# A change to a kernel

A Trainium2 kernel in Tile for eight cores. Each change is traced through the code before it is run; then its result is given, and at the end why.

## The inputs

From the reference program:

~~~python
D_MODEL = 1024
BATCH = 1
SEQ = 512
DEPTH = 1
PLE_DIM = 256
EPS = 1e-6
GLA_HEADS = 4
GLA_DK = D_MODEL // 2 // GLA_HEADS
GLA_DV = D_MODEL // GLA_HEADS
GLA_RANK = 16
GLA_TAU = 16.0
GLA_CHUNK = 64
GLA_QK_W = GLA_HEADS * GLA_DK
GLA_V_W = GLA_HEADS * GLA_DV
ATT_GROUPS = ((128, 1), (512, 4), (2048, 16))
ATT_HEADS_PER_GROUP = 4
ATT_HEAD_DIM = 128
N_ATT_GROUPS = len(ATT_GROUPS)
N_ATT_HEADS = N_ATT_GROUPS * ATT_HEADS_PER_GROUP
ATT_W = ATT_HEADS_PER_GROUP * ATT_HEAD_DIM
ATT_BLOCK = 128
REL_BUCKETS = 32
REL_MAX_DIST = 2048
D_FF = 4 * D_MODEL
NEG_INF = -1e30
SPLIT_SIZES = (GLA_QK_W, GLA_QK_W, GLA_V_W, GLA_V_W, GLA_RANK,
               N_ATT_GROUPS * 3 * ATT_W, 2 * D_MODEL)
IN_COLS = sum(SPLIT_SIZES)
kernel_name = "hybrid_gla_dilated_attn_gated_block"
_drawn_inputs = setup_float32
def setup_float32(seed: int = 0) -> dict:
    key = jax.random.key(0)
    ks = jax.random.split(key, 20)
    def nrm(k, shape, scale):
        return jax.random.normal(k, shape, jnp.float32) * scale
    return {
        "x": nrm(ks[0], (BATCH, SEQ, D_MODEL), 1.0),
        "p": nrm(ks[1], (DEPTH, BATCH, SEQ, PLE_DIM), 1.0),
        "ln1": 1.0 + nrm(ks[2], (DEPTH, D_MODEL), 0.02),
        "w_in": nrm(ks[3], (DEPTH, D_MODEL, IN_COLS), D_MODEL ** -0.5),
        "w_a2": nrm(ks[4], (DEPTH, GLA_RANK, GLA_QK_W), GLA_RANK ** -0.5),
        "b_a": nrm(ks[5], (DEPTH, GLA_QK_W), 0.1),
        "gla_gn": 1.0 + nrm(ks[6], (DEPTH, GLA_V_W), 0.02),
        "w_o_gla": nrm(ks[7], (DEPTH, GLA_V_W, D_MODEL), GLA_V_W ** -0.5),
        "w_o_attn": nrm(ks[8], (DEPTH, ATT_W, D_MODEL), ATT_W ** -0.5),
        "w_out": nrm(ks[9], (DEPTH, D_MODEL, D_MODEL), D_MODEL ** -0.5),
        "ln2": 1.0 + nrm(ks[10], (DEPTH, D_MODEL), 0.02),
        "w_mlp1": nrm(ks[11], (DEPTH, D_MODEL, D_FF), D_MODEL ** -0.5),
        "w_mlp2": nrm(ks[12], (DEPTH, D_FF, D_MODEL), D_FF ** -0.5),
        "ln3": 1.0 + nrm(ks[13], (DEPTH, D_MODEL), 0.02),
        "w_pp": nrm(ks[14], (DEPTH, PLE_DIM, D_MODEL), PLE_DIM ** -0.5),
        "w_pg": nrm(ks[15], (DEPTH, D_MODEL, D_MODEL), D_MODEL ** -0.5),
        "rel_bias": nrm(ks[16], (REL_BUCKETS, N_ATT_HEADS), 0.5),
        "ln_f": 1.0 + nrm(ks[17], (D_MODEL,), 0.02),
    }
def setup_float32(seed=0):
    import zlib
    import numpy as np
    out = dict(_drawn_inputs(seed))
    spreads = {}
    factors = {'ln1': 4.029,
     'b_a': 3.896,
     'gla_gn': 8.0,
     'ln2': 12.282,
     'ln3': 200.0,
     'ln_f': 23.689,
     'rel_bias': 2.988,
     'p': 8.0,
     'w_pp': 8.0,
     'w_pg': 8.0}
    for name, (base, spread) in spreads.items():
        noise = np.random.default_rng([zlib.crc32(name.encode()), seed]).standard_normal(out[name].shape)
        drawn = base * np.exp(spread * noise) if base else spread * noise
        out[name] = __import__('jax').numpy.asarray(drawn.astype(out[name].dtype))
    for name, factor in factors.items():
        out[name] = (out[name] * factor).astype(out[name].dtype)
    return out
def setup_inputs():
    return {k: jnp.asarray(v).astype(jnp.bfloat16) for k, v in setup_float32(0).items()}
~~~

## The kernel

This version passes the check below. Parts that the changes do not touch are left out, as marked.

~~~python
from contextlib import ExitStack
import numpy as np
import ml_dtypes
from concourse import mybir, bass
BF = mybir.dt.bfloat16
F32 = mybir.dt.float32
AF = mybir.ActivationFunctionType
ALU = mybir.AluOpType
AX = mybir.AxisListType
EPS = 1e-6
NEG = -1e30
GROUPS = [list(range(8))]
def input_shard_spec():
    c = ("core_a", "core_b", "hbm")
    return {"w_mlp1": (None, None, c), "w_mlp2": (None, c, None)}
def _bucket(n):
    max_exact = 16
    nf = np.maximum(n, 1).astype(np.float32)
    large = max_exact + (np.log(nf / max_exact) / np.log(2048 / max_exact) * 16).astype(np.int32)
    large = np.minimum(large, 31)
    return np.where(n < max_exact, n, large).astype(np.int32)
def _bf(a):
    return np.asarray(a, dtype=np.float32).astype(ml_dtypes.bfloat16)
def _onehot_table():
    oh = np.zeros((33, 3, 384), np.float32)
    m = np.arange(384)
    delta = 255 - m
    for g in range(3):
        if g == 0:
            ok = (delta >= 0) & (delta <= 128)
            dist = np.maximum(delta, 0)
        elif g == 1:
            ok = (delta >= 0) & (delta <= 128)
            dist = np.maximum(delta, 0) * 4
        else:
            ok = (delta >= 0) & (delta <= 127) & (delta % 4 == 0)
            dist = np.maximum(delta, 0) * 4
        b = _bucket(dist)
        for i in range(384):
            if ok[i]:
                oh[b[i], g, i] = 1.0
            else:
                oh[32, g, i] = NEG
    return oh.reshape(33, 3 * 384)
def _perms():
    pm = np.zeros((128, 5, 128), np.float32)
    for r in range(4):
        for mcol in range(128):
            i = mcol % 32
            pm[127 - (4 * i + r), r, mcol] = 1.0
    for mcol in range(128):
        pm[127 - mcol, 4, mcol] = 1.0
    return pm.reshape(128, 640)
def kernel(tc, ins, outs):
    nc = tc.nc
    pid = nc.partition_id()
    h = pid % 4
    c_id = nc.inline_tensor(_bf(np.eye(128, dtype=np.float32)))
    c_pm = nc.inline_tensor(_bf(_perms()))
    c_oh = nc.inline_tensor(_bf(_onehot_table()))
    cm = np.zeros((128, 64), np.float32)
    for a in range(128):
        cm[a, (a % 64):] = 1.0
    c_mask = nc.inline_tensor(_bf(cm))
    ET = mybir.EngineType
    ENGS = {ET.SP, ET.Pool, ET.PE, ET.DVE, ET.Activation}
    with tc.sbuf_pool(name="sb", bufs=1) as sb, tc.sbuf_pool(name="wk", bufs=2) as wk, \
            tc.psum_pool(name="ps", bufs=8) as psp, tc.manual_schedule(engines=ENGS):
        def bank(dt=F32, shape=(128, 512)):
            return psp.tile(list(shape), dt, name="bank", tag="bank")
        class Acc:
            def __init__(self):
                self.first = None
            def mm(self, out, lhsT, rhs, stop=True, **kw):
                i = nc.tensor.matmul(out, lhsT, rhs, start=self.first is None, stop=stop, skip_group_check=True, **kw)
                if self.first is None:
                    self.first = i
                return i
        pre_pool = ExitStack()
        pp = pre_pool.enter_context(tc.sbuf_pool(name="pre", bufs=1))
        xt = [pp.tile([128, 1024], BF, name=f"xt{T}") for T in range(4)]
        ident = sb.tile([128, 128], BF, name="ident")
        lnv = sb.tile([24, 128], BF, name="lnv")
        oh = pp.tile([33, 1152], BF, name="oh")
        tab = pp.tile([33, 12], BF, name="tab")
        nc.vector.memset(tab[:], 1.0)
        def load_x(T):
            nc.sync.dma_start(out=xt[T][:], in_=ins["x"][0, 128 * T:128 * T + 128, :])
        def load_ln(i, src):
            nc.sync.dma_start(out=lnv[8 * i:8 * i + 8, :], in_=src.rearrange("(k p) -> k p", p=128))
        load_x(0)
        nc.sync.dma_start(out=ident[:], in_=c_id[:])
        load_ln(0, ins["ln1"][0])
        load_x(1)
        load_x(2)
        load_x(3)
        onesb = sb.tile([128, 128], BF, name="onesb")
        nc.vector.memset(onesb[:], 1.0)
        zz = sb.tile([128, 512], BF, name="zz")
        nc.vector.memset(zz[:], 0.0)
        eps = sb.tile([128, 1], F32, name="eps")
        nc.vector.memset(eps[:], EPS)
        ones32 = sb.tile([128, 128], F32, name="ones32")
        nc.vector.memset(ones32[:], 1.0)
        mhalf = sb.tile([128, 4], F32, name="mhalf")
        nc.vector.memset(mhalf[:], -0.5)
        sendO = sb.tile([128, 8, 2, 64], BF, name="sendO")
        sendG = sb.tile([128, 8, 4, 64], BF, name="sendG")
        def warm(n, width=512):
            wb = bank()
            for _ in range(n):
                nc.tensor.matmul(wb[:, 0:width], zz[:, 0:128], zz[:, 0:width], start=True, stop=True)
        nc.scalar.preload_act_table_set("natural_log_exp_and_others")
        tc.mark_branch_hint_location("arms", hint=pid // 4, engines=[ET.PE])
        warm(6)
        ss = sb.tile([128, 4], F32, name="ss")
        rs = sb.tile([128, 4], F32, name="rs")
        hT = pp.tile([128, 8, 512], BF, name="hT")
        identf = sb.tile([128, 128], F32, name="identf")
        lnT = sb.tile([128, 24], F32, name="lnT")
        def square(T, eng):
            junk = pp.tile([128, 1024], BF, name="junk", bufs=2)
            if eng == 0:
                return nc.scalar.activation(out=junk[:], in_=xt[T][:], func=AF.Square, accum_out=ss[:, T:T + 1])
            else:
                return nc.vector.scalar_tensor_tensor(out=junk[:], in0=xt[T][:], scalar=1.0, in1=xt[T][:],
                                               op0=ALU.mult, op1=ALU.mult, accum_out=ss[:, T:T + 1])
        def half(hb):
            pts = [bank(BF, (128, 4, 256)), bank(BF, (128, 4, 256))]
            for Tl in range(2):
                T = 2 * hb + Tl
                for k in range(8):
                    nc.tensor.transpose(pts[k // 4][:, k % 4, 128 * Tl:128 * Tl + 128], xt[T][:, 128 * k:128 * k + 128], ident[:])
            nc.vector.tensor_tensor(out=hT[:, 0:4, 256 * hb:256 * hb + 256], in0=pts[0][:],
                                    in1=lnT[:, 0:4].unsqueeze(2).broadcast_to([128, 4, 256]), op=ALU.mult)
            for k in range(4):
                ev = nc.scalar.activation(out=hT[:, 4 + k, 256 * hb:256 * hb + 256], in_=pts[1][:, k], func=AF.Copy,
                                          scale=lnT[:, 4 + k:5 + k])
            return ev
        negr = sb.tile([1, 128], BF, name="negr")
        nc.vector.memset(negr[:], NEG)
        ind0 = sb.tile([1, 128], BF, name="ind0")
        nc.vector.memset(ind0[:], 0.0)
        nc.vector.memset(ind0[:, 0:32], 1.0)
        rsb = pp.tile([128, 512], F32, name="rsb")
        def diagonals(vals, name):
            vh = wk.tile([128, 4], BF, name=name + "h", tag="vh", bufs=2)
            nc.vector.tensor_copy(out=vh[:], in_=vals[:])
            vl = wk.tile([128, 4], F32, name=name + "l", tag="vl", bufs=2)
            nc.vector.tensor_tensor(out=vl[:], in0=vals[:], in1=vh[:], op=ALU.subtract)
            dgs = []
            for part in (vals, vl):
                dg = wk.tile([128, 4, 128], BF, name=name, tag="dg", bufs=4)
                for T in range(4):
                    if part is vl and T < 2:
                        nc.scalar.activation(out=dg[:, T], in_=ident[:], func=AF.Copy, scale=vl[:, T:T + 1])
                    else:
                        nc.vector.tensor_scalar(out=dg[:, T], in0=ident[:], scalar1=part[:, T:T + 1], scalar2=None, op0=ALU.mult)
                dgs.append(dg)
            return dgs
        def spread_mm(dgs):
            bc = bank(F32, (128, 4, 128))
            for i, dg in enumerate(dgs):
                nc.tensor.matmul(bc[:], onesb[:], dg[:], start=i == 0, stop=i == 1)
            return bc
        def spread(vals, name):
            return spread_mm(diagonals(vals, name))
        def prefix():
            lnp = bank(BF, (128, 32))
            nc.tensor.transpose(lnp[:, 0:8], lnv[0:8, :], ident[0:8, 0:8])
            nc.vector.tensor_copy(out=lnT[:, 0:8], in_=lnp[:, 0:8])
            square(0, 0)
            square(1, 1)
            half(0)
            half(1)
            warm(5)
        def statistics(rest=True):
            square(2, 0)
            if rest:
                square(3, 1)
            nc.scalar.activation(out=rs[:], in_=ss[:], func=AF.Ln, scale=1.0 / 1024, bias=eps[:])
            nc.scalar.activation(out=rs[:], in_=rs[:], func=AF.Exp, scale=-0.5)
        nc.gpsimd.tensor_copy(out=identf[:], in_=ident[:])
        def spread_rs():
            bc = spread(rs, "dgr")
            nc.vector.tensor_copy(out=rsb[:], in_=bc[:].rearrange("p a b -> p (a b)"))
        wi = ins["w_in"][0].rearrange("(k p) n -> p k n", p=128)
        def proj_d(w, c0, width=128):
            ps = bank()
            for k in range(8):
                nc.tensor.matmul(ps[0:width, :], w[:, k, c0:c0 + width], hT[:, k, :], start=k == 0, stop=k == 7)
            return ps
        def wtile(name, shape):
            return sb.tile(shape, BF, name=name)
        def load(t, src, a0, a1, step=2):
            for a in range(a0, a1, step):
                nc.sync.dma_start(out=t[:, a:a + step], in_=src[:, a:a + step])
        def rows(nm):
            return ins[nm][0].rearrange("(k p) n -> p k n", p=128)
# ... lines 200 to 202 left out
        xo = sb.tile([64, 1024], BF, name="xo")
        po = sb.tile([64, 256], BF, name="po")
        def late_loads():
            nc.sync.dma_start(out=xo[:], in_=ins["x"][0][bass.ds(pid * 64, 64), :])
            nc.sync.dma_start(out=po[:], in_=ins["p"][0, 0][bass.ds(pid * 64, 64), :])
            load_ln(1, ins["ln2"][0])
            load_ln(2, ins["ln3"][0])
            load(wpp, rows("w_pp"), 0, 2)
            load(woa, rows("w_o_attn"), 0, 4)
            load(wog, rows("w_o_gla"), 0, 8)
            load(wout, rows("w_out"), 0, 6)
        def later_loads():
            load(wout, rows("w_out"), 6, 8)
            load(w1, rows("w_mlp1"), 0, 8, 4)
        prefix()
        recvG = sb.tile([128, 8, 4, 64], BF, name="recvG")
        recvO = sb.tile([128, 8, 2, 64], BF, name="recvO")
        pieces = [(0, 2), (2, 5), (5, 8)]
        sendX = [sb.tile([128, b - a, 64], BF, name=f"sendX{a}") for a, b in pieces]
        recvX = [sb.tile([128, 8, b - a, 64], BF, name=f"recvX{a}") for a, b in pieces]
# ... lines 223 to 225 left out
        with tc.If(pid >= 4, preferred_fallthrough_block=True, label="arms") as cmp:
            with tc.sbuf_pool(name="att", bufs=1) as ab:
                nc.sync.dma_start(out=tab[0:32, :], in_=ins["rel_bias"][:, :])
                nc.sync.dma_start(out=oh[:], in_=c_oh[:])
                hold = ab.tile([1, 8], F32, name="hold")
                nc.vector.memset(hold[:], 0.0)
                gps = []
                grow = ab.tile([12, 1152], BF, name="grow")
                scr = nc.dram_tensor("scr", [12, 1152], BF)
                sap = scr[:]
                wp = {}
                R = ab.tile([128, 512], BF, name="R")
                pm = ab.tile([128, 640], BF, name="pm")
                wv12 = ab.tile([128, 8, 2, 128], BF, name="wv12")
                order = [(0, 0), (0, 1), (1, 0), (1, 1), (2, 0), (2, 1), (0, 2), (1, 2), (2, 2)]
                def load_w(n0, n1):
                    for g, j in order[n0:n1]:
# ... lines 243 to 245 left out
                        else:
                            t = ab.tile([128, 8, 128], BF, name=f"w{g}{j}")
# ... lines 248 to 275 left out
                def qk(g, j):
                    ps = proj_d(wp[g, j], 0)
                    return ps
                def qk_out(g, j, ps):
                    t = ab.tile([128, 512], BF, name=f"p{g}{j}")
                    if j == 0:
                        nc.vector.scalar_tensor_tensor(out=t[:], in0=ps[:], scalar=128 ** -0.5, in1=rsb[:], op0=ALU.mult, op1=ALU.mult)
                        qT[g] = t
                    else:
                        nc.vector.tensor_tensor(out=t[:], in0=ps[:], in1=rsb[:], op=ALU.mult)
                        kT[g] = t
                statistics(False)
# ... lines 288 to 297 left out
                rsr = ab.tile([128, 4], F32, name="rsr")
                nc.vector.tensor_copy(out=rsr[:], in_=rsrp[:])
                PT = ab.tile([128, 4, 4, 128], BF, name="PT")
                negm = ab.tile([128, 4], F32, name="negm")
                Z = ab.tile([128, 4], F32, name="Z")
                Ps = []
                def scores(r):
                    S = bank()
# ... lines 306 to 319 left out
                    P = ab.tile([128, 512], BF, name="P", tag="P", bufs=4)
                    nc.scalar.activation(out=P[:], in_=S[:], func=AF.Exp, bias=negm[:, r:r + 1], accum_out=Z[:, r:r + 1])
                    Ps.append(P)
                def ptrans(r):
                    ptp = bank(BF, (128, 4, 128))
                    for c in range(4):
                        nc.tensor.transpose(ptp[:, c], Ps[r][:, 128 * c:128 * c + 128], ident[:])
                    if r % 2 == 0:
                        nc.vector.tensor_copy(out=PT[:, :, r, :], in_=ptp[:])
                    else:
                        nc.scalar.copy(out=PT[:, :, r, :], in_=ptp[:])
                V0 = ab.tile([128, 4, 128], BF, name="V0")
                V12 = ab.tile([128, 4, 2, 128], BF, name="V12")
# ... lines 333 to 344 left out
                rz = ab.tile([128, 4], F32, name="rz")
                rzb = ab.tile([128, 4, 128], F32, name="rzb")
# ... lines 347 to 381 left out
        with cmp.Else():
            with tc.sbuf_pool(name="gla", bufs=1) as ab:
                wq = ab.tile([128, 8, 128], BF, name="wq")
                nc.sync.dma_start(out=wq[:], in_=wi[:, :, bass.ds(h * 128, 128)])
                wa = ab.tile([128, 8, 32], BF, name="wa")
                nc.gpsimd.memset(wa[:], 0.0)
                nc.sync.dma_start(out=wa[:, :, 0:16], in_=wi[:, :, 3072:3088])
                wa2 = ab.tile([128, 128], BF, name="wa2")
# ... lines 390 to 392 left out
                wk_ = ab.tile([128, 8, 128], BF, name="wkk")
                nc.sync.dma_start(out=wk_[:], in_=wi[:, :, bass.ds(h * 128 + 512, 128)])
                ba = ab.tile([128, 1], BF, name="ba")
                nc.gpsimd.dma_start(out=ba[:], in_=ins["b_a"][0][bass.ds(h * 128, 128)].unsqueeze(1))
                cmask = ab.tile([128, 64], BF, name="cmask")
                nc.sync.dma_start(out=cmask[:], in_=c_mask[:])
                wv = ab.tile([128, 8, 256], BF, name="wv")
                nc.sync.dma_start(out=wv[:], in_=wi[:, :, bass.ds(h * 256 + 1024, 256)])
                wr = ab.tile([128, 8, 256], BF, name="wr")
                nc.sync.dma_start(out=wr[:], in_=wi[:, :, bass.ds(h * 256 + 2048, 256)])
                gn = ab.tile([128, 2], BF, name="gn")
                nc.gpsimd.dma_start(out=gn[:], in_=ins["gla_gn"][0][bass.ds(h * 256, 256)].rearrange("(s p) -> p s", p=128))
                wg = []
                for i in range(2):
                    t = ab.tile([128, 8, 256], BF, name=f"wg{i}")
# ... lines 408 to 410 left out
                baf = ab.tile([128, 1], F32, name="baf")
                nc.gpsimd.tensor_copy(out=baf[:], in_=ba[:])
                gnh = ab.tile([128, 2], F32, name="gnh")
                nc.gpsimd.tensor_scalar(out=gnh[:], in0=gn[:], scalar1=0.5, scalar2=1.0, op0=ALU.mult, op1=ALU.mult)
                seg = ab.tile([128, 512], F32, name="seg")
                nc.gpsimd.memset(seg[:], 1.0)
                nc.gpsimd.memset(seg[:, ::64], 0.0)
                ATs = ab.tile([128, 4, 128], BF, name="ATs")
                nc.gpsimd.memset(ATs[:], 0.0)
                koP = ab.tile([128, 2, 4, 128], BF, name="koP")
# ... lines 421 to 428 left out
                haT = ab.tile([128, 512], BF, name="haT")
                nc.vector.tensor_tensor(out=haT[:], in0=psa[:], in1=rsb[:], op=ALU.mult)
                psk = proj_d(wk_, 0)
                qn = ab.tile([128, 512], F32, name="qn")
# ... lines 433 to 435 left out
                v = ab.tile([128, 4, 256], BF, name="v")
                vps = []
                for T2 in range(2):
                    ps = bank(F32, (128, 2, 256))
                    acc = Acc()
                    for j in range(2):
                        T = 2 * T2 + j
                        for k in range(8):
                            acc.mm(ps[:, j], hT[:, k, 128 * T:128 * T + 128], wv[:, k, :], stop=k == 7)
                    vps.append(ps)
                def v_out(T):
                    nc.scalar.activation(out=v[:, T], in_=vps[T // 2][:, T % 2], func=AF.Copy, scale=rs[:, T:T + 1])
                t1 = ab.tile([128, 512], F32, name="t1")
                nc.scalar.activation(out=t1[:], in_=zp[:], func=AF.Abs, bias=baf[:])
                mn = ab.tile([128, 512], F32, name="mn")
# ... lines 451 to 454 left out
                B = ab.tile([128, 512], F32, name="B")
                nc.vector.tensor_tensor_scan(B[:], seg[:], mn[:], 0.0, ALU.mult, ALU.add)
                kn = ab.tile([128, 512], F32, name="kn")
                nc.vector.tensor_tensor(out=kn[:], in0=psk[:], in1=rsb[:], op=ALU.mult)
                Bv = B[:].rearrange("p (n c) -> p n c", c=64)
                eb = ab.tile([128, 512], F32, name="eb")
                nc.scalar.activation(out=eb[:], in_=B[:], func=AF.Exp, scale=1.0 / 16)
                enb = ab.tile([128, 512], F32, name="enb")
# ... lines 463 to 465 left out
                eo = ab.tile([128, 512], F32, name="eo")
# ... lines 467 to 472 left out
                qd = ab.tile([128, 512], BF, name="qd")
                nc.vector.tensor_tensor(out=qd[:], in0=qn[:], in1=eb[:], op=ALU.mult)
                kin = ab.tile([128, 512], BF, name="kin")
                nc.vector.tensor_tensor(out=kin[:], in0=kn[:], in1=enb[:], op=ALU.mult)
                kou = ab.tile([128, 512], BF, name="kou")
                nc.vector.tensor_tensor(out=kou[:], in0=kn[:], in1=eo[:], op=ALU.mult)
                def gate_mm(i, ps=None, k0=0, k1=8):
                    ps = ps or bank()
                    for k in range(k0, k1):
                        nc.tensor.matmul(ps[:], wg[i // 2][:, k, 128 * (i % 2):128 * (i % 2) + 128], hT[:, k, :], start=k == 0, stop=k == 7)
                    return ps
                def gate_scaled(ps):
                    gt = ab.tile([128, 512], F32, name="gt", bufs=2)
                    nc.vector.tensor_tensor(out=gt[:], in0=ps[:], in1=rsb[:], op=ALU.mult)
                    return gt
                def gate_tanh(i, gt):
                    nc.scalar.activation(out=sendG[:, :, i, :], in_=gt[:].rearrange("p (r t) -> p r t", t=64), func=AF.Tanh, scale=0.5)
                def gate_out(i, ps):
                    gate_tanh(i, gate_scaled(ps))
                rr, th = [], []
                for s in range(2):
                    ps = proj_d(wr, 128 * s)
                    t = ab.tile([128, 512], F32, name=f"rr{s}")
                    nc.vector.tensor_tensor(out=t[:], in0=ps[:], in1=rsb[:], op=ALU.mult)
                    rr.append(t)
                    t = ab.tile([128, 512], F32, name=f"th{s}")
                    nc.scalar.activation(out=t[:], in_=rr[s][:], func=AF.Tanh, scale=0.5)
                    th.append(t)
                AT = bank(F32, (128, 4, 64))
# ... lines 502 to 504 left out
                    accs[pr].mm(AT[64 * pr:64 * pr + 64, T], kin[:, 64 * n:64 * n + 64], qd[:, 64 * n:64 * n + 64])
                kop = bank(BF, (128, 4, 128))
                for T in range(4):
                    nc.tensor.transpose(kop[:, T], kou[:, 128 * T:128 * T + 128], ident[:])
                g0 = gate_mm(0, None, 0, 4)
                for pr in range(2):
                    q0 = 64 * pr
                    nc.vector.tensor_copy(out=koP[q0:q0 + 64, pr], in_=kop[q0:q0 + 64])
                for pr in range(2):
                    q0 = 64 * pr
                    nc.vector.tensor_tensor(out=ATs[q0:q0 + 64, :, q0:q0 + 64], in0=AT[q0:q0 + 64],
                                            in1=cmask[q0:q0 + 64].unsqueeze(1).broadcast_to([64, 4, 64]), op=ALU.mult)
                ups = []
                for T in range(4):
                    up2 = bank(F32, (128, 2, 256))
                    acc = Acc()
                    for pr in range(2):
                        if 2 * T + pr < 7:
                            acc.mm(up2[:, pr], koP[:, pr, T], v[:, T])
                            ups.append(up2[:, pr])
                gate_mm(0, g0, 4, 8)
                Sf = None
                Sb = []
                for n in range(7):
                    s_new = ab.tile([128, 256], F32, name=f"S{n}")
                    if n == 0:
                        nc.vector.tensor_copy(out=s_new[:], in_=ups[n])
                    else:
                        nc.vector.scalar_tensor_tensor(out=s_new[:], in0=Sf[:], scalar=ebv[:, n, 63:64], in1=ups[n],
                                                       op0=ALU.mult, op1=ALU.add)
                    Sf = s_new
                    s_b = ab.tile([128, 256], BF, name=f"Sb{n}")
                    nc.gpsimd.tensor_copy(out=s_b[:], in_=s_new[:])
                    Sb.append(s_b)
                gate_out(0, g0)
                sg = []
                for s in range(2):
                    t = ab.tile([128, 512], F32, name=f"sg{s}")
                    nc.vector.scalar_tensor_tensor(out=t[:], in0=th[s][:], scalar=1.0, in1=rr[s][:], op0=ALU.add, op1=ALU.mult)
                    sg.append(t)
                g1 = gate_mm(1)
                gt1 = gate_scaled(g1)
                oT = [bank(), bank()]
                accs = [Acc(), Acc()]
                for T in range(4):
                    for s in range(2):
                        accs[s].mm(oT[s][:, 128 * T:128 * T + 128], v[:, T, 128 * s:128 * s + 128], ATs[:, T])
                for n in range(1, 8):
                    for s in range(2):
                        accs[s].mm(oT[s][:, 64 * n:64 * n + 64], Sb[n - 1][:, 128 * s:128 * s + 128],
                                   qd[:, 64 * n:64 * n + 64])
                sq = []
                for s in range(2):
                    t = ab.tile([128, 512], BF, name=f"sq{s}")
                    nc.scalar.activation(out=t[:], in_=oT[s][:], func=AF.Square)
                    sq.append(t)
                gate_tanh(1, gt1)
                g2 = gate_mm(2, None, 0, 6)
                sqp = bank(F32, (128, 4))
                acc = Acc()
                for T in range(4):
                    for s in range(2):
                        acc.mm(sqp[:, T:T + 1], sq[s][:, 128 * T:128 * T + 128], onesb[:, 0:1], stop=s == 1)
                gate_mm(2, g2, 6, 8)
                ro = ab.tile([128, 4], F32, name="ro")
                nc.vector.tensor_scalar(out=ro[:], in0=sqp[:], scalar1=1.0 / 256, scalar2=EPS, op0=ALU.mult, op1=ALU.add)
                nc.gpsimd.tensor_tensor(out=ro[:], in0=ro[:], in1=mhalf[:], op=ALU.pow)
                o1 = [ab.tile([128, 512], F32, name=f"o1{s}") for s in range(2)]
                nc.vector.scalar_tensor_tensor(out=o1[0][:], in0=oT[0][:], scalar=gnh[:, 0:1], in1=sg[0][:], op0=ALU.mult, op1=ALU.mult)
                og = ab.tile([128, 512], F32, name="og")
                nc.scalar.activation(out=og[:], in_=oT[1][:], func=AF.Copy, scale=gnh[:, 1:2])
                nc.gpsimd.tensor_tensor(out=o1[1][:], in0=og[:], in1=sg[1][:], op=ALU.mult)
                gt2 = gate_scaled(g2)
                dgo = diagonals(ro, "dgo")
                gate_tanh(2, gt2)
                g3 = gate_mm(3)
                bc = spread_mm(dgo)
                warm(4)
                gate_out(3, g3)
                for s in range(2):
                    nc.vector.tensor_tensor(out=sendO[:, :, s, :], in0=o1[s][:].rearrange("p (r t) -> p r t", t=64),
                                            in1=bc[:].rearrange("p a b -> p (a b)").rearrange("p (r t) -> p r t", t=64), op=ALU.mult)
        pre_pool.close()
        with tc.sbuf_pool(name="late", bufs=1, reuse_waits="tile") as lt:
            n0 = cc.remote_dma_broadcast_einops(recvO[:], sendO[:], remote_sem=cc.sems[0], rearrange="R p S s t -> S p R s t")
            n1 = cc.remote_dma_broadcast_einops(recvG[:], sendG[:], remote_sem=cc.sems[1], rearrange="R p S s t -> S p R s t")
            nc.vector.tensor_copy(out=wout[0:1, 6, 0:1], in_=sendO[0:1, 0, 0, 0:1])
            later_loads()
            lnp2 = bank(BF, (128, 24))
            nc.tensor.transpose(lnp2[:], lnv[:], ident[0:24, 0:24])
            nc.vector.tensor_copy(out=lnT[:, 8:24], in_=lnp2[:, 8:24])
            ln2h = sb.tile([128, 8], F32, name="ln2h")
            nc.gpsimd.tensor_scalar(out=ln2h[:], in0=lnT[:, 8:16], scalar1=0.5, scalar2=1.0, op0=ALU.mult, op1=ALU.mult)
            xop = bank(BF, (128, 8, 64))
            for k in range(8):
                nc.tensor.transpose(xop[:, k], xo[:, 128 * k:128 * k + 128], ident[0:64, 0:64])
            xoT = lt.tile([128, 8, 64], BF, name="xoT")
            nc.vector.tensor_scalar(out=xoT[:], in0=xop[:], scalar1=2.0, scalar2=None, op0=ALU.mult)
            pairm = lt.tile([128, 2, 64], F32, name="pairm")
            for j in range(2):
                nc.gpsimd.tensor_tensor(out=pairm[:, j], in0=identf[:, 0:64], in1=identf[:, 64:128], op=ALU.add)
            pop = bank(BF, (128, 2, 64))
            for k in range(2):
                nc.tensor.transpose(pop[:, k], po[:, 128 * k:128 * k + 128], ident[0:64, 0:64])
            warm(1)
            poT = lt.tile([128, 2, 64], BF, name="poT")
            nc.vector.tensor_copy(out=poT[:], in_=pop[:])
            ppp = bank()
            acc = [Acc(), Acc()]
            for k in range(2):
                for hf in range(2):
                    acc[hf].mm(ppp[64 * hf:64 * hf + 64, :], poT[:, k], wpp[:, k, 512 * hf:512 * hf + 512], stop=k == 1)
            pph = lt.tile([128, 512], F32, name="pph")
            nc.scalar.mul(out=pph[:], in_=ppp[:], mul=0.5)
            cc.wait_inc(cc.sems[0], n0, acquire=[recvO[:]])
            cc.wait_inc(cc.sems[1], n1, acquire=[recvG[:]])
            ygs, yas = [bank(F32, (128, 4, 64)) for _ in range(2)], [bank(F32, (128, 4, 64)) for _ in range(2)]
            mixT = lt.tile([128, 8, 64], BF, name="mixT")
            rGv = recvG[:].rearrange("p r s t -> p (r s) t")
            for q in range(2):
                yg, ya = ygs[q], yas[q]
                accg, acca = Acc(), Acc()
                for m in range(4 * q, 4 * q + 4):
                    for k in range(4):
                        acca.mm(ya[:, m - 4 * q], woa[:, k, 128 * m:128 * m + 128], recvO[:, 4 + k, 0], stop=k == 3)
                for m in range(4 * q, 4 * q + 4):
                    for k in range(8):
                        accg.mm(yg[:, m - 4 * q], wog[:, k, 128 * m:128 * m + 128], recvO[:, k // 2, k % 2], stop=k == 7)
                sl = slice(4 * q, 4 * q + 4)
                tb = lt.tile([128, 4, 64], F32, name="tb", bufs=2)
                nc.vector.scalar_tensor_tensor(out=tb[:], in0=rGv[:, 8 + 4 * q:12 + 4 * q], scalar=1.0, in1=ya[:], op0=ALU.add, op1=ALU.mult)
                ta = lt.tile([128, 4, 64], F32, name="ta", bufs=2)
                nc.vector.scalar_tensor_tensor(out=ta[:], in0=rGv[:, 4 * q:4 * q + 4], scalar=1.0, in1=yg[:], op0=ALU.add, op1=ALU.mult)
                nc.vector.tensor_tensor(out=mixT[:, sl], in0=ta[:], in1=tb[:], op=ALU.add)
            x1p = [bank(F32, (128, b - a, 64)) for a, b in pieces]
            x1tp = bank()
            accx = [Acc() for _ in pieces]
            acct = [Acc(), Acc()]
            x1t = lt.tile([128, 512], F32, name="x1t")
            x1h = lt.tile([128, 8, 64], BF, name="x1h")
            x1l = lt.tile([128, 8, 64], BF, name="x1l")
            junk2 = lt.tile([128, 512], BF, name="junk2")
            ss1 = lt.tile([128, 1], F32, name="ss1")
            r2 = lt.tile([128, 1], F32, name="r2")
            ni = []
            for c, (a, b) in enumerate(pieces):
                accx[c].mm(x1p[c][:], ident[:], xoT[:, a:b], stop=False)
            for kh in range(2):
                for c, (a, b) in enumerate(pieces):
                    for m in range(a, b):
                        for k in range(4 * kh, 4 * kh + 4):
                            accx[c].mm(x1p[c][:, m - a], wout[:, k, 128 * m:128 * m + 128], mixT[:, k], stop=k == 7)
                    if kh == 1:
                        nc.vector.tensor_tensor(out=sendX[c][:], in0=x1p[c][:],
                                                in1=ln2h[:, a:b].unsqueeze(2).broadcast_to([128, b - a, 64]), op=ALU.mult)
                        ni.append(cc.remote_dma_broadcast_einops(recvX[c][:], sendX[c][:], remote_sem=cc.sems[2 + c], repeat="R p k t -> S p R k t"))
            for c, (a, b) in enumerate(pieces):
                nc.scalar.activation(out=x1h[:, a:b], in_=x1p[c][:], func=AF.Copy, scale=0.5)
            for c, (a, b) in enumerate(pieces):
                nc.vector.scalar_tensor_tensor(out=x1l[:, a:b], in0=x1p[c][:], scalar=0.5, in1=x1h[:, a:b], op0=ALU.mult, op1=ALU.subtract)
            for c in range(len(pieces)):
                cc.wait_inc(cc.sems[2 + c], ni[c], acquire=[recvX[c][:]])
            exchange.close()
            def fold3(k0, k1):
                for k in range(k0, k1):
                    nc.vector.tensor_scalar(out=wpg[:, k], in0=wpg[:, k], scalar1=lnT[:, 16 + k:17 + k], scalar2=None, op0=ALU.mult)
            wpg = lt.tile([128, 8, 1024], BF, name="wpg")
            lnF = lt.tile([128, 512], BF, name="lnF")
            nc.vector.tensor_copy(out=w2[0:1, 0, 0:1], in_=recvX[2][0:1, 0, 0, 0:1])
            load(w2, rows("w_mlp2"), 0, 4)
            load(wpg, rows("w_pg"), 0, 8)
            for hf in range(2):
                nc.sync.dma_start(out=lnF[64 * hf:64 * hf + 64, :],
                                  in_=ins["ln_f"][512 * hf:512 * hf + 512].unsqueeze(0).broadcast_to([64, 512]))
            pairs = pairm[:].rearrange("p a b -> p (a b)")
            aT = lt.tile([128, 4, 512], BF, name="aT")
            zb = [bank() for _ in range(4)]
            def turn(part, last):
                for m in range(4):
                    for hf in range(2):
                        acct[hf].mm(x1tp[64 * hf:64 * hf + 64, 128 * m:128 * m + 128], part[:, 4 * hf + m], ident[:], stop=last)
            turn(x1h, False)
            for c, (a, b) in enumerate(pieces):
                if c == 1:
                    turn(x1l, True)
                    nc.scalar.copy(out=x1t[:], in_=x1tp[:])
                    nc.scalar.activation(out=junk2[:], in_=x1t[:], func=AF.Square, accum_out=ss1[:])
                if c == 2:
                    sp2 = bank(F32, (128, 1))
                    nc.tensor.matmul(sp2[:], pairs, ss1[:], start=True, stop=True)
                    nc.vector.tensor_scalar(out=r2[:], in0=sp2[:], scalar1=1.0 / 1024, scalar2=EPS, op0=ALU.mult, op1=ALU.add)
                    nc.vector.reciprocal(r2[:], r2[:])
                for f in range(4):
                    for k in range(a, b):
                        nc.tensor.matmul(zb[f][:].rearrange("p (r t) -> p r t", t=64), w1[:, k, 128 * f:128 * f + 128],
                                         recvX[c][:, :, k - a, :], start=k == 0, stop=k == 7)
            for f in range(4):
                rl = lt.tile([128, 512], F32, name="rl", bufs=2)
                nc.scalar.activation(out=rl[:], in_=zb[f][:], func=AF.Relu)
                nc.vector.scalar_tensor_tensor(out=aT[:, f], in0=zb[f][:], scalar=0.0, in1=rl[:], op0=ALU.max, op1=ALU.mult)
            nc.scalar.preload_act_table_set("exp_and_others")
            fold3(0, 5)
            chunks = [(0, 256), (256, 384), (384, 512)]
            sendM = [lt.tile([128, 8, b - a], BF, name=f"sendM{a}") for a, b in chunks]
            recvM = [lt.tile([128, 8, b - a], BF, name=f"recvM{a}") for a, b in chunks]
            fin = [lt.tile([128, 8, 256], BF, name=f"fin{q}") for q in range(2)]
            exchange = ExitStack()
            cc = exchange.enter_context(tc.collective(replica_groups=GROUPS, sems=len(chunks) + 2,
                                                      shared_outs=[t[:] for t in recvM + fin]))
            ni = []
            for c, (a, b) in enumerate(chunks):
                W = b - a
                nb = 512 // W
                mp = [bank(F32, (128, nb, W)) for _ in range(8 // nb)]
                accm = [[Acc(), Acc()] for _ in mp]
                seq = [(f, S) for f in range(4) for S in range(8)] if c == 0 else [(f, S) for S in range(8) for f in range(4)]
                for f, S in seq:
                    for hf in range(2):
                        accm[S // nb][hf].mm(mp[S // nb][64 * hf:64 * hf + 64, S % nb], aT[:, f, 64 * S:64 * S + 64],
                                             w2[:, f, 512 * hf + a:512 * hf + b], stop=f == 3)
                for i, t in enumerate(mp):
                    if c == 2 and i == 1:
                        nc.scalar.copy(out=sendM[c][:, 4:6, :], in_=t[:, 0:2])
                        nc.vector.tensor_copy(out=sendM[c][:, 6:8, :], in_=t[:, 2:4])
                    elif i % 2 == 0:
                        nc.scalar.copy(out=sendM[c][:, nb * i:nb * i + nb, :], in_=t[:])
                    else:
                        nc.vector.tensor_copy(out=sendM[c][:, nb * i:nb * i + nb, :], in_=t[:])
                if c == 0:
                    fold3(5, 8)
                ni.append(cc.remote_dma_broadcast_einops(recvM[c][:], sendM[c][:], remote_sem=cc.sems[c], rearrange="R p S c -> S p R c"))
            for c in range(len(chunks)):
                cc.wait_inc(cc.sems[c], ni[c], acquire=[recvM[c][:]])
            x2b = lt.tile([128, 512], BF, name="x2b")
            x2 = lt.tile([128, 512], F32, name="x2")
            x2T = lt.tile([128, 4, 128], BF, name="x2T")
            ss3 = lt.tile([128, 4], F32, name="ss3")
            U = bank()
            accu = [Acc(), Acc()]
            sp3 = bank(F32, (128, 1))
            sms = {}
            def total(j):
                sms[j] = bank(F32, (128, 128))
                c = 0 if j < 2 else j - 1
                a = 128 * j - chunks[c][0]
                for R_ in range(8):
                    nc.tensor.matmul(sms[j][:], ident[:], recvM[c][:, R_, a:a + 128], start=R_ == 0, stop=R_ == 7)
            def cols(j):
                return slice(128 * j, 128 * j + 128)
            def residual(j):
                nc.vector.scalar_tensor_tensor(out=x2b[:, cols(j)], in0=sms[j][:], scalar=r2[:], in1=x1t[:, cols(j)], op0=ALU.mult, op1=ALU.add)
                nc.scalar.activation(out=junk2[:, cols(j)], in_=x2b[:, cols(j)], func=AF.Square, accum_out=ss3[:, j:j + 1])
            def features(j):
                tp = bank(BF, (128, 128))
                nc.tensor.transpose(tp[:], x2b[:, cols(j)], ident[:])
                nc.vector.tensor_copy(out=x2T[:, j], in_=tp[:])
            def residual_f32(j):
                nc.vector.scalar_tensor_tensor(out=x2[:, cols(j)], in0=sms[j][:], scalar=r2[:], in1=x1t[:, cols(j)], op0=ALU.mult, op1=ALU.add)
            def gate_cols(j):
                for up in range(2):
                    k = 4 * up + j
                    for hf in range(2):
                        accu[hf].mm(U[64 * hf:64 * hf + 64, :], x2T[:, j, 64 * up:64 * up + 64],
                                    wpg[:, k, 512 * hf:512 * hf + 512], stop=k == 7)
            total(0)
            residual(0)
            total(1)
            residual(1)
            total(2)
            features(0)
            residual(2)
            features(1)
            gate_cols(0)
            features(2)
            nc.gpsimd.tensor_tensor(out=ss3[:, 0:1], in0=ss3[:, 0:1], in1=ss3[:, 1:2], op=ALU.add)
            nc.gpsimd.tensor_tensor(out=ss3[:, 0:1], in0=ss3[:, 0:1], in1=ss3[:, 2:3], op=ALU.add)
            nc.tensor.matmul(sp3[:], pairs, ss3[:, 0:1], start=True, stop=False, skip_group_check=True)
            total(3)
            residual(3)
            gate_cols(1)
            features(3)
            nc.tensor.matmul(sp3[:], pairs, ss3[:, 3:4], start=False, stop=True, skip_group_check=True)
            gate_cols(2)
            gate_cols(3)
            warm(9)
            r3h = lt.tile([128, 1], F32, name="r3h")
            nc.vector.tensor_scalar(out=r3h[:], in0=sp3[:], scalar1=4.0 / 1024, scalar2=4.0 * EPS, op0=ALU.mult, op1=ALU.add)
            nc.gpsimd.tensor_tensor(out=r3h[:], in0=r3h[:], in1=mhalf[:, 0:1], op=ALU.pow)
            for j in range(4):
                residual_f32(j)
            x3 = lt.tile([128, 512], F32, name="x3")
            x3l = lt.tile([128, 512], F32, name="x3l")
            ss4 = lt.tile([128, 2], F32, name="ss4")
            sp4 = bank(F32, (128, 1))
            th = lt.tile([128, 512], F32, name="thf")
            gp = lt.tile([128, 512], F32, name="gpf")
            for q in range(2):
                sl = slice(256 * q, 256 * q + 256)
                nc.scalar.activation(out=th[:, sl], in_=U[:, sl], func=AF.Tanh, scale=r3h[:])
            halves = [slice(0, 256), slice(256, 512)]
            for sl in halves:
                nc.vector.scalar_tensor_tensor(out=gp[:, sl], in0=th[:, sl], scalar=1.0, in1=pph[:, sl], op0=ALU.add, op1=ALU.mult)
            for q, sl in enumerate(halves):
                nc.vector.tensor_tensor(out=x3[:, sl], in0=gp[:, sl], in1=x2[:, sl], op=ALU.add)
                nc.scalar.activation(out=junk2[:, sl], in_=x3[:, sl], func=AF.Square, accum_out=ss4[:, q:q + 1])
                nc.tensor.matmul(sp4[:], pairs, ss4[:, q:q + 1], start=q == 0, stop=q == 1)
            for q, sl in enumerate(halves):
                (nc.gpsimd if q == 0 else nc.vector).tensor_tensor(out=x3l[:, sl], in0=x3[:, sl], in1=lnF[:, sl], op=ALU.mult)
            rf = lt.tile([128, 1], F32, name="rf")
            nc.vector.tensor_scalar(out=rf[:], in0=sp4[:], scalar1=1.0 / 1024, scalar2=EPS, op0=ALU.mult, op1=ALU.add)
            nc.gpsimd.tensor_tensor(out=rf[:], in0=rf[:], in1=mhalf[:, 0:1], op=ALU.pow)
            sendF = [lt.tile([128, 256], BF, name=f"sendF{q}") for q in range(2)]
            nc.vector.tensor_scalar(out=sendF[0][:], in0=x3l[:, 0:256], scalar1=rf[:], scalar2=None, op0=ALU.mult)
            nc.scalar.activation(out=sendF[1][:], in_=x3l[:, 256:512], func=AF.Copy, scale=rf[:])
            ni = []
            for q in range(2):
                ni.append(cc.remote_dma_broadcast_einops(fin[q][:], sendF[q][:], remote_sem=cc.sems[len(chunks) + q], repeat="R p c -> S p R c"))
            for q in range(2):
                cc.wait_inc(cc.sems[len(chunks) + q], ni[q], acquire=[fin[q][:]])
            exchange.close()
            for q in range(2):
                for hf in range(2):
                    c0 = 512 * hf + 256 * q
                    (nc.sync if hf == 0 else nc.scalar).dma_start(out=outs[0][0][:, c0:c0 + 256].rearrange("(r t) c -> t r c", t=64),
                                                                  in_=fin[q][64 * hf:64 * hf + 64])
~~~

## The check

Each version is built for the chip and then run in the instruction-level simulator with its race detector on. The run must end, and the outputs must be finite and agree with the reference within bounds. A version can fail by a data race, a semaphore race, a deadlock, NaN or inf, wrong values, a read of memory that it has not written, or a refusal by the build. The simulator fills memory that was never written with NaN and refuses most reads of bytes that still belong to an earlier tile. Tile gives a tile its slot at its first write; tiles of one tag take their slots in the order in which the code first writes them, while other ready work may be reordered; a deadlock over slots is found when the kernel is built.

## Change 1, to the kernel above

~~~diff
--- before.py
+++ after.py
@@ -4,6 +4,7 @@
 from concourse import mybir, bass
 BF = mybir.dt.bfloat16
 F32 = mybir.dt.float32
+F32R = mybir.dt.float32r
 AF = mybir.ActivationFunctionType
 ALU = mybir.AluOpType
 AX = mybir.AxisListType
@@ -65,7 +66,8 @@
     ET = mybir.EngineType
     ENGS = {ET.SP, ET.Pool, ET.PE, ET.DVE, ET.Activation}
     with tc.sbuf_pool(name="sb", bufs=1) as sb, tc.sbuf_pool(name="wk", bufs=2) as wk, \
-            tc.psum_pool(name="ps", bufs=8) as psp, tc.manual_schedule(engines=ENGS):
+            tc.psum_pool(name="ps", bufs=8) as psp, tc.manual_schedule(engines=ENGS), \
+            nc.allow_low_precision(reason="sums of squares kept to 12 bits for the pair-sum matmuls"):
         def bank(dt=F32, shape=(128, 512)):
             return psp.tile(list(shape), dt, name="bank", tag="bank")
         class Acc:
@@ -600,7 +602,7 @@
                 nc.tensor.transpose(xop[:, k], xo[:, 128 * k:128 * k + 128], ident[0:64, 0:64])
             xoT = lt.tile([128, 8, 64], BF, name="xoT")
             nc.vector.tensor_scalar(out=xoT[:], in0=xop[:], scalar1=2.0, scalar2=None, op0=ALU.mult)
-            pairm = lt.tile([128, 2, 64], F32, name="pairm")
+            pairm = lt.tile([128, 2, 64], F32R, name="pairm")
             for j in range(2):
                 nc.gpsimd.tensor_tensor(out=pairm[:, j], in0=identf[:, 0:64], in1=identf[:, 64:128], op=ALU.add)
             pop = bank(BF, (128, 2, 64))
@@ -644,7 +646,7 @@
             x1h = lt.tile([128, 8, 64], BF, name="x1h")
             x1l = lt.tile([128, 8, 64], BF, name="x1l")
             junk2 = lt.tile([128, 512], BF, name="junk2")
-            ss1 = lt.tile([128, 1], F32, name="ss1")
+            ss1 = lt.tile([128, 1], F32R, name="ss1")
             r2 = lt.tile([128, 1], F32, name="r2")
             ni = []
             for c, (a, b) in enumerate(pieces):
@@ -738,7 +740,7 @@
             x2b = lt.tile([128, 512], BF, name="x2b")
             x2 = lt.tile([128, 512], F32, name="x2")
             x2T = lt.tile([128, 4, 128], BF, name="x2T")
-            ss3 = lt.tile([128, 4], F32, name="ss3")
+            ss3 = lt.tile([128, 4], F32R, name="ss3")
             U = bank()
             accu = [Acc(), Acc()]
             sp3 = bank(F32, (128, 1))
@@ -794,7 +796,7 @@
                 residual_f32(j)
             x3 = lt.tile([128, 512], F32, name="x3")
             x3l = lt.tile([128, 512], F32, name="x3l")
-            ss4 = lt.tile([128, 2], F32, name="ss4")
+            ss4 = lt.tile([128, 2], F32R, name="ss4")
             sp4 = bank(F32, (128, 1))
             th = lt.tile([128, 512], F32, name="thf")
             gp = lt.tile([128, 512], F32, name="gpf")
~~~

### Trace

1. The diff, in order.
 - `F32R = mybir.dt.float32r` adds a dtype name.
 - The outer `with` gains `nc.allow_low_precision(...)`, covering the whole body.
 - `pairm`, [128, 2, 64], becomes F32R; `pairs` is its view [128, 128], the stationary operand.
 - `ss1`, [128, 1], becomes F32R.
 - `ss3`, [128, 4], becomes F32R.
 - `ss4`, [128, 2], becomes F32R.
 No PSUM bank, semaphore, tag, shape or index changes.

2. Space and slots. float32r is four bytes wide, so `pairm` stays at 512 bytes per partition, `ss1` at 4, `ss3` at 16 and `ss4` at 8. Starts such as `ss4[:, 1:2]`, at byte 4, and `ss3[:, 3:4]`, at byte 12, stay multiples of the element size. Nothing moves.

3. Who writes `pairm`? For j=0 and j=1, `nc.gpsimd.tensor_tensor(out=pairm[:, j], in0=identf[:, 0:64], in1=identf[:, 64:128], op=ALU.add)` writes all 128 elements. The inputs are F32 in SBUF, copied from `ident` on GpSimd. The values are 0 and 1, exact in any reduced mantissa. No memset or DMA touches the tile, so there is no casting DMA.

4. Who writes `ss1`? `nc.scalar.activation(out=junk2[:], in_=x1t[:], func=AF.Square, accum_out=ss1[:])`. This is an accumulator output in a reduced type. A builder check for low-precision accumulation would look here, and the new context encloses the line. The read follows in `nc.tensor.matmul(sp2[:], pairs, ss1[:], start=True, stop=True)`, with both operands F32R and the output F32 in PSUM. The pair of types agrees.

5. `ss3` by hand. `residual(0)`, `residual(1)` and `residual(2)` write columns 0, 1 and 2. GpSimd adds column 1, then column 2, into column 0 in place, with all three operands F32R in SBUF. The first matmul reads 0:1 with `start=True`; `residual(3)` writes column 3; the second matmul reads 3:4 with `start=False`. Each column is written before it is read. The two GpSimd adds work on the same partitions, so each Q7 core reads only what it wrote. Neither is a mixed-type matmul.

6. `ss4` by hand. At q=0, Square accumulates column 0 and the matmul starts. At q=1, column 1 is written and the matmul adds with `start=False`. `pairs` is F32R and `sp4` is F32. No other reader of `ss1`, `ss3` or `ss4` is printed outside these matmuls and adds.

7. Do the values survive? The reason string speaks of 12 bits. A relative rounding near 2^-12 is 2.4e-4 on a positive sum of squares, and about half that after the -0.5 power. The affected factors are `r2`, `r3h` and `rf`. The results are later sent as bf16, whose step is far coarser. The gate behind `ln3` sees a relative change near 1e-4 in its tanh argument, which moves saturated gates hardly at all. Wrong values are not suggested, and no new NaN source exists.

8. PSUM zero regions. The PSUM page of the Trainium skill says float32r matmuls force col_grp to 0xf, while clearing follows the written quadrants. Here M is 128, so all four quadrants are written anyway. `sp2`, `sp3` and `sp4` are each a bank of their own, and no neighbour's bits are cleared. `sp3` keeps its start then add sequence.

9. Is the float32r matmul legal in this shape? The moving operand is [128, 1] in all five calls, and the output is [128, 1]: one column, an odd count. `ss3[:, 3:4]` and `ss4[:, 1:2]` also start on an odd element. Plain F32 took this shape, but the operands now select a different matmul form. The Trainium skill does not say what counts that form accepts. `allow_low_precision` addresses precision in step 4 and does nothing for operand shape. This question stays open.

10. Ordering. Each matmul still depends on its tile through the same accesses, no wait is removed, and no engine assignment changes. Races and deadlock gain no path.

11. Weighing. Data flow, space, accumulation and rounding all close. The one exposed point is step 9: every converted matmul streams a single float32r column. If the instruction rules ask for an even column count, the first such matmul, into `sp2`, is refused at build on every schedule. That possibility outweighs the others narrowly, so the forecast leans towards a refusal, with a pass as the close alternative.

Verdict before the run: the build refuses it (chance of passing: 42 in 100).

### Result

The version passed the check.

## Why change 1 passed

A near version was refused by the build:

~~~text
ValueError: Not accumulating in float32! This might be a precision bug. Fix or silence `with nc.allow_low_precision(reason=...):`
~~~

From that version to this one:

~~~diff
--- before.py
+++ after.py
@@ -67,5 +67,6 @@
     ENGS = {ET.SP, ET.Pool, ET.PE, ET.DVE, ET.Activation}
     with tc.sbuf_pool(name="sb", bufs=1) as sb, tc.sbuf_pool(name="wk", bufs=2) as wk, \
-            tc.psum_pool(name="ps", bufs=8) as psp, tc.manual_schedule(engines=ENGS):
+            tc.psum_pool(name="ps", bufs=8) as psp, tc.manual_schedule(engines=ENGS), \
+            nc.allow_low_precision(reason="sums of squares kept to 12 bits for the pair-sum matmuls"):
         def bank(dt=F32, shape=(128, 512)):
             return psp.tile(list(shape), dt, name="bank", tag="bank")
~~~

The change turns four small tiles into float32r: `pairm`, `ss1`, `ss3` and `ss4`. Three of them receive sums of squares through `accum_out=`, as in `nc.scalar.activation(out=junk2[:], in_=x1t[:], func=AF.Square, accum_out=ss1[:])`. That is where it could break first. The near version has the same four tiles but not the context line, and the build refused it with "Not accumulating in float32!". The message says what was refused here: an accumulation into something other than float32 that does not stand inside `nc.allow_low_precision(reason=...)`. The message names no instruction; the `accum_out=` lines are the likely trigger. The added line sits in the outer `with` of `kernel`, so it encloses them all.

The rest holds by the code. Each matmul pairs F32R `pairs` with an F32R column, so the operand types agree, and each output is an F32 bank. `pairm` holds only 0 and 1. By the reason string the sums keep 12 bits, a relative change of about 2^-12, halved by the -0.5 power in `r3h` and `rf`; `r2` is a plain reciprocal and takes it whole. The run found the outputs within bounds. Widths stay four bytes, and no wait or engine changes. The pass also shows that the build accepts a one-column float32r moving operand.

On a chip. No chip run of this version is shown, and a pass in the simulator leaves that open.

The trace in hindsight. Step 9 tipped the forecast. It took `nc.tensor.matmul(sp2[:], pairs, ss1[:], start=True, stop=True)` and supposed that a float32r matmul might need an even column count. No printed line supports such a rule, and step 9 itself says "This question stays open." The verdict then rested on that open question, although steps 2 to 8 and 10 had found no fault in the points that they traced through the code. Step 4 had reached the one check that the diff addresses and saw that the context encloses the line. The added `nc.allow_low_precision` should have been weighed as the answer to the only refusal in view.

Step 7 is wrong in one count: it lets the -0.5 power halve the error in all three factors. `r2` comes from `nc.vector.reciprocal(r2[:], r2[:])`, which passes about 2.4e-4 on unhalved. That is still well below a bf16 step, so its finding stands. Step 5 is loose where it says that each Q7 core reads only what it wrote: the adds also read columns that ScalarE wrote through `accum_out=`, and those need the cross-engine waits, which the change leaves in place. Only the partial sum in column 0 passes from one add to the next on the same core.

To carry over. When an accumulator output of `nc.scalar.activation` changes from float32 to float32r, check that `nc.allow_low_precision` encloses every such write and that both matmul operands change together. A shape rule that is only supposed should not outweigh risks that the code closes.
